# A change to a kernel

A Trainium2 kernel in raw Bass. Each change is traced through the code before it is run; then its result is given, and at the end why.

## The inputs

From the reference program:

~~~python
D_MODEL = 1024
BATCH = 1
SEQ = 1024
DEPTH = 1
M_WIDTH = D_MODEL // 2
M_HEADS = 4
M_HEAD_DIM = M_WIDTH // M_HEADS
M_CHUNK = 64
M_CONV = 4
N_WIDTH = D_MODEL - M_WIDTH
N_HEADS = 8
N_KV_GROUPS = 2
N_HEAD_DIM = N_WIDTH // N_HEADS
KV_WIDTH = N_KV_GROUPS * N_HEAD_DIM
CMP_BLOCK = 32
CMP_STRIDE = 16
CMP_HIDDEN = 2 * N_HEAD_DIM
SLC_BLOCK = 64
SLC_TOPK = 16
WINDOW = 512
NSA_Q_BLOCK = 32
ROPE_THETA = 10000.0
MOE_GROUPS = 4
EXPERTS_PER_GROUP = 8
N_EXPERTS = MOE_GROUPS * EXPERTS_PER_GROUP
TOP_K_IN_GROUP = 2
EXPERT_FF = D_MODEL // 2
MOE_ROW_BLOCK = 128
RMS_EPS = 1e-6
IN_WIDTHS = (M_WIDTH, M_WIDTH, M_WIDTH, M_WIDTH, M_HEADS, M_HEADS, N_WIDTH, KV_WIDTH, KV_WIDTH, KV_WIDTH, KV_WIDTH, KV_WIDTH, KV_WIDTH, 3 * N_HEADS)
IN_WIDTH = sum(IN_WIDTHS)
kernel_name = 'hybrid_mlstm_nsa_hmoe_block'
~~~

The reference program's inputs, by name, type and shape:

~~~text
x: float32 [1, 1024, 1024]
c: float32 [1, 1024]
positions: int32 [1, 1024]
ada_w: float32 [1, 1024, 6144]
ada_b: float32 [1, 6144]
norm_mix_pre: float32 [1, 1024]
norm_mix_post: float32 [1, 1024]
norm_ffn_pre: float32 [1, 1024]
norm_ffn_post: float32 [1, 1024]
w_in: float32 [1, 1024, 3360]
mlstm_conv_w: float32 [1, 4, 1024]
mlstm_gate_b: float32 [1, 8]
mlstm_head_norm: float32 [1, 512]
cmp_pe_k: float32 [1, 32, 64]
cmp_w1_k: float32 [1, 2048, 128]
cmp_w2_k: float32 [1, 128, 64]
cmp_pe_v: float32 [1, 32, 64]
cmp_w1_v: float32 [1, 2048, 128]
cmp_w2_v: float32 [1, 128, 64]
w_out: float32 [1, 1024, 1024]
router_grp_w: float32 [1, 1024, 4]
router_grp_b: float32 [1, 4]
router_exp_w: float32 [1, 1024, 32]
router_exp_b: float32 [1, 32]
expert_w1: float32 [1, 32, 1024, 512]
expert_w3: float32 [1, 32, 1024, 512]
expert_w2: float32 [1, 32, 512, 1024]
~~~

## The kernel

This version passes the check below. Parts that the changes do not touch are left out, as marked.

~~~python
from contextlib import ExitStack
import numpy as np
import concourse.bass as bass
from concourse import mybir
F32 = mybir.dt.float32
I32 = mybir.dt.int32
BF16 = mybir.dt.bfloat16
ALU = mybir.AluOpType
ACT = mybir.ActivationFunctionType
AX = mybir.AxisListType
P = 128
S = D = 1024
# ... lines 13 to 22 left out
NE = 32
NOV = 24
NB = 57
# ... lines 26 to 30 left out
MKT = 12294
# ... lines 32 to 34 left out
QT = RING0 + 8192
KSL, KWN, KCT = QT + 4096, QT + 5120, QT + 6144
VV = QT + 8224
MQT = VV + 2048
YM = MQT + 4096
SMALL = YM + 4096
WORDS = 53200
MH_SCALE = float(np.float32(P ** -0.5))
TWO_PI = 2 * np.pi
PI2_MID = float(np.round((TWO_PI - 6.28125) * 2 ** 21) / 2 ** 21)
PI2 = (6.28125, PI2_MID, TWO_PI - 6.28125 - PI2_MID)
PI_IN = 3.1415925
ROUND = 1.5 * 2 ** 23
# ... lines 48 to 69 stand in the diff
    fills[SLOT_OF[u]] += 1
    FILLS[u] = 16 * fills[SLOT_OF[u]]
OVER_SLOT = [[SLOT_OF[USES[len(LOADS) - NS + 3 * s + j]] for j in range(3)] for s in range(2)]
OVER_FILLS = [[16 * fills[j] for j in slots] for slots in OVER_SLOT]
# ... lines 74 to 80 stand in the diff
    jobs += [("tok", t) for t in range(NT)] + [("kwn", c) for c in range(CH)] + ["gT"]
    for j in range(4):
        jobs += [("q", j, c) for c in range(CH)] + [("ada", 4)] * (j == 2)
    jobs += ["gcol", ("ada", 5)] + [(n, c) for n in ("kc", "ksl", "vc") for c in range(CH)] + [("ada", 6)]
    for j in range(4):
        jobs += [("mq", j, c) for c in range(CH)] + [("ada", 6 + j)] * (j > 0)
    for j in range(4):
        jobs += [("mk", j, c) for c in range(CH)] + [("ada", 10 + j)] * (j < 2)
    jobs += [("chid", 0), ("chid", 1), "kcmp", "vcmp"]
    jobs += [("mv", t) for t in range(NT)]
    jobs += [("S", 0), ("kr", 0)]
    for c in range(NT):
        jobs += [("mo", c)]
# ... lines 94 to 98 left out
        before = [("xT2", t - 1, 0), ("xT2", t - 1, 1)] if t else []
# ... lines 100 to 102 left out
    return {n: i for i, n in enumerate(jobs)}
def ring_items(d):
# ... lines 105 to 108 left out
    piece = lambda col, at, w: (col, 0, w_in[:, :, at:at + w])
# ... lines 110 to 118 left out
    items.append((2, [(2048 * a, 0, d["cmp_w1_" + n].rearrange("(k p) n -> p k n", p=P)) for a, n in enumerate("kv")]))
# ... lines 120 to 125 left out
def build(nc, d, out):
    JOB = job_list()
    ITEMS = ring_items(d)
    with ExitStack() as ctx:
        def sem(name):
            return ctx.enter_context(nc.semaphore(name))
        arena = ctx.enter_context(nc.sbuf_tensor("arena", [P, WORDS], F32))
        ps = ctx.enter_context(nc.psum_tensor("ps", [P, 8, 512], F32))
        def view(at, *shape, parts=P):
            n = int(np.prod(shape))
            v = arena[0:parts, at:at + n]
# ... lines 137 to 142 left out
        def tiny(*shape, parts=P, dt=F32):
            at = small[0]
            small[0] += int(np.prod(shape))
            assert small[0] <= WORDS
            v = view(at, *shape, parts=parts)
# ... lines 148 to 169 left out
        at = [RING0]
        def temp(*shape):
            v = view(at[0], *shape)
            at[0] += int(np.prod(shape))
            assert at[0] <= RING0 + 4096
# ... lines 175 to 192 left out
        ada_sum = [view(at_, 4, 512) for at_ in (CONV, YM + 2048, YM + 2048)]
# ... lines 194 to 241 left out
        act_step, dve_step, pool_step = sem("act_step"), sem("dve_step"), sem("pool_step")
# ... lines 243 to 267 left out
        iota_b, iota128 = view(MKT + 10604, NB), view(MKT + 10476, P)
        iota32, iota8, iota4 = view(MKT + 10388, NE), view(MKT + 10420, 8), view(MKT + 10428, 4)
# ... lines 270 to 272 left out
        key_bias, pos_id = view(MKT + 10664, NE), view(MKT + 10700, 1)
        lane_hot = view(RING0, NT * P).bitcast(BF16).rearrange("p (n l) -> p n l", l=P)
        tok_hot = view(RING0 + 2 * NT * P, 2 * NT * NB).bitcast(BF16).rearrange("p (n a b) -> p n a b", a=2, b=NB)
# ... lines 276 to 282 left out
        row_tok = tiny(NB, dt=I32)
        block_tab = tiny(32, parts=1, dt=I32)
        expert_at = tiny(1, dt=I32)
        ra = [RING0 + 3456]
        def route(*shape, dt=F32):
            v = view(ra[0], *shape)
            ra[0] += int(np.prod(shape))
            assert ra[0] <= RING0 + 8192
            return v if dt is F32 else v.bitcast(dt)
        mg, sg_, ig, m1, i1, m2, i2, e2 = (route(NT) for _ in range(8))
        dg, eqg, ohg = route(NT, 4), route(NT, 4), route(NT, 4)
        lin, eqe, cand, oh1, oh2 = (route(NT, 8) for _ in range(5))
        prod = route(NT, 4, 8)
        hot2 = route(2, NT * NE)
        hot = [hot2[:, k, :].rearrange("p (t g e) -> p t g e", g=4, e=8) for k in range(2)]
        rank, slot, far = (route(NT, NE) for _ in range(3))
        hots = route(NT * NE // 2).bitcast(BF16).rearrange("p (t e) -> p t e", e=NE)
        tile_part = route(NB)
        counts = route(NE, NT)
        picked = view(RING0 + 1024, 2, NT * NE)
# ... lines 303 to 309 stand in the diff
        ov_cmp = route(NOV, NE)
        tabf = route(32)
        lane_i, blk_i = route(2, NT, dt=I32), route(2, NT, dt=I32)
        lane_f, blk_f = route(2, NT), route(2, NT)
        w_up = [view(at_, KT, FF) for at_ in SLOT]
        w_down = [view(at_, 4, D) for at_ in SLOT]
        xg = [view(RING0 + D * i, D) for i in range(2)]
        xgT = [view(RING0 + D * (2 + i), KT, P) for i in range(2)]
        yo = [view(RING0 + D * (4 + i), D) for i in range(2)]
        act1 = [view(RING0 + D * 6 + 512 * i, FF) for i in range(2)]
        hid_e = [view(RING0 + D * 7 + 512 * i, FF) for i in range(2)]
        hid_T = [view(VV + 512 * i, 4 * P) for i in range(2)]
        idx_col = [tiny(1, dt=I32) for _ in range(2)]
        sum_g, rs_g = tiny(2), tiny(2)
        assert small[0] <= late_end
        NG = NT
        NACC = 4
        x2_slot = SLOT_OF[(1, NQ - 1)]
# ... lines 328 to 336 left out
        d_y = nc.dram_tensor("d_y", (NB * P, D), F32).ap()
# ... lines 338 to 349 left out
        idx_ready = [sem(f"idx_ready{i}") for i in range(2)]
        xg_in = [sem(f"xg_in{i}") for i in range(2)]
        xg_turned, xgT_ready = sem("xg_turned"), sem("xgT_ready")
        up_half, up_done, silu_done, hid_done = sem("up_half"), sem("up_done"), sem("silu_done"), sem("hid_done")
        hid_turned, hidT_ready = sem("hid_turned"), sem("hidT_ready")
        down_done, yo_ready = sem("down_done"), sem("yo_ready")
        y_stored = [sem(f"y_stored{i}") for i in range(2)]
        table_ready = sem("table_ready")
# ... lines 358 to 404 left out
        def scores_during(t, kind, b, n_blocks):
# ... lines 406 to 408 left out
            return [n for j, n in enumerate(ahead) if j * spread // len(ahead) == b]
# ... lines 410 to 412 left out
        for i, (t, kind, b) in enumerate(steps):
# ... lines 414 to 416 left out
            first = [n for n in now if after and n[0:2] == after[0:2]]
            for n in first:
# ... lines 419 to 421 left out
            for n in now:
                if n not in first:
# ... lines 424 to 454 left out
        for i, (slot_, pieces) in enumerate(ITEMS):
# ... lines 456 to 464 left out
            def link(ins):
                count[0] += 1
                ins.then_inc(step, 1)
                eng.wait_ge(step, count[0])
            return link
        block = ctx.enter_context(nc.Block())
# ... lines 471 to 474 left out
        def _(sp):
# ... lines 476 to 500 left out
            with nc.allow_non_contiguous_dma(reason="small gate weights and columns, once"):
                for a, n in enumerate("kv"):
# ... lines 503 to 530 left out
            sp.dma_start(shift_f, d_mod[1].rearrange("(p k) -> p k", p=P)).then_inc(mod_hop, 16)
            sp.wait_ge(pool_const, 3)
            for b in range(NB):
                r = 0 if b >= NE else rows_of(b)
                if r < P:
                    sp.dma_start(d_y[b * P + r:(b + 1) * P, :].rearrange("p (a n) -> p a n", a=4),
                                 zero_row[r:P, :].unsqueeze(1).broadcast_to([P - r, 4, 256])).then_inc(y_zeroed, 16)
            sp.wait_ge(stage_end["D"], 4)
            def load_weight(j, n, e):
                src = d[f"expert_w{n}"][bass.ds(e, 1)]
                if n == 2:
                    sp.dma_start(w_down[j], src.rearrange("a (k p) n -> p (a k) n", p=P)).then_inc(w_in[j], 16)
                else:
# ... lines 544 to 552 stand in the diff
                    sp.wait_ge(up_done, q + 1)
                else:
                    sp.wait_ge(down_done, q + 1)
            for t in range(2):
                sp.dma_start(xt[t], d["x"][t * P:(t + 1) * P, :]).then_inc(xt_in[t], 16)
            for v in range(5):
                load_static(v)
            for t in range(NT):
                sp.wait_ge(x2_done, t + 1)
                to = out[t * P:(t + 1) * P, :] if t < NACC else d_x2[(t - NACC) * P:(t - NACC + 1) * P, :]
                sp.dma_start(to, xt[t % 2]).then_inc(x2_stored[t % 2], 16)
                sp.wait_ge(xn2_done, t + 1)
                sp.dma_start(d_xn[t * P:(t + 1) * P, :], xn2[t % 2]).then_inc(xn_stored[t % 2], 16)
                if t + 2 < NT:
                    sp.wait_ge(x2_stored[t % 2], 16 * (t // 2) + 16)
                    sp.wait_ge(psum_ready, JOB[("xT2", t, 1)] + 1)
                    sp.dma_start(xt[t % 2], d["x"][(t + 2) * P:(t + 3) * P, :]).then_inc(xt_in[t % 2], 16)
                if t == NT - 2:
                    sp.wait_ge(psum_ready, JOB[("yT", NT - 1, 1)] + 1)
                    load_static(5)
                    load_static(6)
            sp.wait_ge(psum_ready, JOB[("xT2", NT - 1, 1)] + 1)
            for s in range(2):
                sp.wait_ge(x2_stored[s], 16 * NT // 2)
            load_static(7)
            for s in range(2):
# ... lines 579 to 610 stand in the diff
                sp.wait_ge(g_done, t + 1)
                sp.dma_start(out[t * P:(t + 1) * P, :], y1[t]).then_inc(out_stored, 16)
            sp.wait_ge(out_stored, 16 * (NT - NACC))
        @block.gpsimd
        def _(pool):
            link = chain(pool, pool_step)
            link(nc.gpsimd.memset(ident, 0.0))
            link(nc.gpsimd.affine_select(out=ident, in_=ident, compare_op=ALU.not_equal, fill=1.0, base=0,
                                         pattern=[[-1, P]], channel_multiplier=1))
            link(nc.gpsimd.tensor_copy(ident_b, ident))
            link(nc.gpsimd.memset(k_pair, 0.0))
            link(nc.gpsimd.memset(v_pair, 0.0))
            link(nc.gpsimd.memset(cmask, 0.0))
# ... lines 624 to 652 left out
                nc.gpsimd.affine_select(out=m, in_=m, compare_op=ALU.is_ge, fill=NEG, base=0,
                                        pattern=[[-1, P]], channel_multiplier=1)
            nc.gpsimd.affine_select(out=mask_w[:, 0:P], in_=mask_w[:, 0:P], compare_op=ALU.is_gt, fill=NEG, base=0,
                                    pattern=[[1, P]], channel_multiplier=-1)
            end_stage(pool, "C")
            nc.gpsimd.memset(zero_row, 0.0).then_inc(pool_const, 1)
            link(nc.gpsimd.memset(ones_sq, 1.0))
            link(nc.gpsimd.memset(ones_b, 1.0))
            link(nc.gpsimd.memset(lower, 0.0))
            link(nc.gpsimd.affine_select(out=lower, in_=lower, compare_op=ALU.is_gt, fill=-1.0, base=0,
                                         pattern=[[1, P]], channel_multiplier=-1))
            for v_, n_, b_ in ((iota32, NE, 0), (iota8, 8, 0), (iota4, 4, 0), (iota8m, 8, -64), (iota4m, 4, -64),
                               (iota_o, NOV, 0), (iota_b, NB, 0), (iota128, P, 0)):
# ... lines 666 to 673 stand in the diff
                for k in range(4):
                    w = ring[n][:, k, :]
                    nc.gpsimd.tensor_scalar(w, w, cols[:, 88 + k:89 + k], None, ALU.mult).then_inc(wout_scaled, 1)
            pool.wait_ge(y_zeroed, 16 * (NB - CAP_STEPS[0]))
            end_stage(pool, "D")
            for s in range(2):
                pool.wait_ge(xn_stored[s], 16 * NT // 2)
            end_stage(pool, "E")
            def gather_rows(q):
                rows, place = STEP_ROWS[q], ORDER[q]
                if q >= 2:
                    pool.wait_ge(xg_turned, q - 1)
                pool.indirect_dma_start(xg[q % 2][0:rows, :], None, d_xn,
                                        bass.IndirectOffsetOnAxis(ap=row_tok[0:rows, place:place + 1], axis=0),
                                        bounds_check=S - 1, oob_is_err=False).then_inc(xg_in[q % 2], 16)
# ... lines 689 to 708 stand in the diff
                for k, y in enumerate((y1, y2)):
                    pool.indirect_dma_start(y[t], None, d_y,
                                            bass.IndirectOffsetOnAxis(ap=dest[:, k, t:t + 1], axis=0)).then_inc(y_in[t], 16)
            def add_to_residual(t):
                pool.wait_ge(g_done, t + 1)
                pool.dma_start(out[t * P:(t + 1) * P, :], y1[t], accum_op=ALU.add).then_inc(out_added, 16)
            for t in range(NT - 2):
                gather_results(t)
            for t in range(NACC):
                add_to_residual(t)
                if NT - 2 + t < NT:
                    gather_results(NT - 2 + t)
            pool.wait_ge(out_added, 16 * NACC)
        @block.scalar
        def _(act):
# ... lines 724 to 804 left out
            for i, n in enumerate(("mq", "mk")):
# ... lines 806 to 875 left out
            for e in EVENTS:
                if e[0] == "scores":
# ... lines 878 to 884 left out
                    else:
                        n = key_count(t, kind)
                        for g in range(2):
                            act.wait_ge(row_max, u + g + 1)
                            p_ = probs[kind][g][h][:, 0:n]
                            nc.scalar.activation(p_, p_, ACT.Exp, scale=-1.0, bias=nmax[:, (u + g) % 8:(u + g) % 8 + 1],
                                                 accum_out=sums[:, t % 2, "csw".index(kind), 2 * h + g:2 * h + g + 1])\
# ... lines 892 to 894 left out
                if e[0] == "out_copy":
# ... lines 896 to 899 left out
                    nc.scalar.copy(out_T["sw".index(kind)], ps[:, 6, :]).then_inc(out_copied, 1)
# ... lines 901 to 938 left out
            def gated(q, s, rows):
                act.wait_ge(up_half, q + 1)
                for width in parts_of(rows):
                    if width == P:
                        last = nc.scalar.activation(act1[s], ps[:, 2, :], ACT.Silu)
                    elif width == 64:
                        last = nc.scalar.activation(act1[s][64:128, :], ps[0:64, 2, :], ACT.Silu)
                    else:
                        last = nc.scalar.activation(hid_e[s][64:128, 0:256], ps[0:64, 3, 0:256], ACT.Silu)
                last.then_inc(silu_done, 1)
            def store(q, s, rows, place):
                act.wait_ge(yo_ready, q + 1)
                to = d_y[bass.ds(P * place, P), :]
                for width in parts_of(rows):
                    if width == P:
                        for n in range(2):
                            act.dma_start(to[64 * n:64 * n + 64, :], yo[s][64 * n:64 * n + 64, :]).then_inc(y_stored[s], 16)
                    elif width == 64:
                        for n in range(2):
                            act.dma_start(to[0:64, 512 * n:512 * n + 512], yo[s][64 * n:64 * n + 64, 0:512]).then_inc(y_stored[s], 16)
                    else:
                        for n in range(4):
                            act.dma_start(to[rows - 32:rows, 256 * n:256 * n + 256], yo[s][32 * n:32 * n + 32, 512:768])\
                               .then_inc(y_stored[s], 16)
            for q in range(NQ):
                gated(q, q % 2, STEP_ROWS[q])
                if q:
                    store(q - 1, (q - 1) % 2, STEP_ROWS[q - 1], ORDER[q - 1])
# ... lines 967 to 979 stand in the diff
            act.sem_inc(store_seen, 1)
            act.drain().then_inc(stage_f, 1)
            act.wait_ge(stage_f, 4)
            def scale_first(t):
                act.wait_ge(y_in[t], 32)
                nc.scalar.activation(y1[t], y1[t], ACT.Copy, scale=gates2[:, 0, t:t + 1]).then_inc(g_scaled, 1)
            scale_first(0)
            for t in range(NT):
                if t + 1 < NT:
                    scale_first(t + 1)
                act.wait_ge(g_added, t + 1)
                if t >= 2:
# ... lines 992 to 997 left out
        def _(pe):
            def last_of(ins):
                ins.then_inc(psum_ready, 1)
            def item(i):
# ... lines 1002 to 1012 left out
            def modulation_rows(i):
                b = claim(pe, ("adam", i))
                w = item(IT_ADA[i])
# ... lines 1016 to 1052 left out
            def tokens(name, w, at_col, width, t):
                b = claim(pe, name)
                for k in range(KT):
                    if name == ("tok", 0) and k in ON_DVE:
                        pe.wait_ge(hT_dve, ON_DVE.index(k) + 1)
                    elif name == ("tok", 0):
                        pe.wait_ge(hT_act, ON_ACT.index(k) + 1)
# ... lines 1060 to 1062 left out
            w = item(IT_KWN)
# ... lines 1064 to 1071 left out
            w = item(IT_NQ)
# ... lines 1073 to 1079 left out
            for n, a in enumerate((u_, dec_, em_, wp_)):
# ... lines 1081 to 1083 left out
            w = item(IT_KC)
            for n, at_ in (("kc", 0), ("ksl", 256), ("vc", 128)):
                for c in range(CH):
                    features((n, c), lambda k: w[:, k, at_:at_ + P], c)
            last_of(modulation(claim(pe, ("ada", 6)), 6, 0))
            for i, (n, it) in enumerate((("mq", IT_MQ), ("mk", IT_MK))):
                w = item(it)
# ... lines 1091 to 1097 left out
            item(IT_CMP)
# ... lines 1099 to 1117 left out
            w = item(IT_MV)
# ... lines 1119 to 1143 left out
            w_gate = item(IT_MO)
# ... lines 1145 to 1166 left out
            for e in EVENTS:
                if e[0] == "scores":
# ... lines 1169 to 1180 left out
                    else:
                        src = kslT if kind == "s" else kwnT
                        first, n = P * key_blocks(t, kind)[0], key_count(t, kind)
                        for i, at_ in enumerate(range(0, n, 512)):
                            w = min(512, n - at_)
                            for g in range(2):
                                half = slice(HD * g, HD * g + HD)
                                b = ps[:, banks[g * len(banks) // 2 + i], 0:w]
                                last = nc.tensor.matmul(b, qT[half, h, at_t], src[half, first + at_:first + at_ + w],
# ... lines 1190 to 1208 left out
                if e[0] == "values":
# ... lines 1210 to 1219 left out
                    else:
                        k = "sw".index(kind)
# ... lines 1222 to 1244 left out
            def e_turn(t):
                for n, y in enumerate((ym, yn)):
# ... lines 1247 to 1296 left out
            for n in range(2 * NT):
                if n % 4 == 0:
                    pe.wait_ge(slots_hot, n // 4 + 1)
                last = nc.tensor.matmul(b[:, 0:2 * NB], lane_hot[:, n, :], tok_hot[:, n].rearrange("p a b -> p (a b)"),
# ... lines 1301 to 1303 left out
            def f_turn(q, s, rows, landed, first=False):
                pe.wait_ge(xg_in[s], 16 * landed)
                if not first:
                    pe.wait_ge(xgT_ready, q)
                for k in range(KT):
                    last = nc.tensor.transpose(turned_at(k, rows), xg[s][0:rows, k::KT], ident[0:rows, 0:rows])
                last.then_inc(xg_turned, 1)
            def f_up(q, s, rows, slots, loaded):
                pe.wait_ge(xgT_ready, q + 1)
                if rows == P:
                    for n in range(2):
                        pe.wait_ge(w_in[slots[n]], loaded[n])
                        for k in range(KT):
                            last = nc.tensor.matmul(ps[:, 2 + n, :], xgT[s][:, k, :], w_up[slots[n]][:, k, :],
                                                    start=(k == 0), stop=(k == KT - 1))
                        last.then_inc((up_half, up_done)[n], 1)
                    return
                for n in range(2):
                    pe.wait_ge(w_in[slots[n]], loaded[n])
                for width in parts_of(rows):
                    lo, span = rows - 32 if width == 32 else 0, 512 * width // 64
                    for k in range(KT):
                        for j in range(P // width):
                            n, at_ = span * j // 512, span * j % 512
                            last = nc.tensor.matmul(ps[width * j:width * j + width, 2 if width == 64 else 3, 0:span],
                                                    xgT[s][:, k, lo:lo + width], w_up[slots[n]][:, k, at_:at_ + span],
                                                    start=(k == 0), stop=(k == KT - 1))
                            if k == KT - 1 and at_ + span == 512 and width == parts_of(rows)[-1]:
                                last.then_inc((up_half, up_done)[n], 1)
            def f_turn_hidden(q, s, rows):
# ... lines 1334 to 1339 left out
                if rows % 64:
                    at_ = 4 * (rows - 32)
                    for k in range(2):
                        last = nc.tensor.transpose(ps[:, 4 + s, at_ + 64 * k:at_ + 64 * k + 64], act1[s][0:64, P * k:P * k + P],
                                                   ident[0:64, 0:64])
                last.then_inc(hid_turned, 1)
            def f_down(q, s, rows, slot, loaded, first=False):
                pe.wait_ge(hidT_ready, q + 1)
                pe.wait_ge(w_in[slot], loaded)
                if not first:
                    pe.wait_ge(yo_ready, q)
                for width in parts_of(rows):
                    for k in range(4):
                        if width == 32:
                            at_ = 4 * (rows - 32) + 64 * (k % 2) + 32 * (k // 2)
                        else:
                            at_ = width * k
                        span = min(512, D * width // P)
                        for j in range(D // span):
                            if width == P:
                                dst = ps[:, 6 + j, :]
                            else:
                                dst = ps[width * j:width * j + width, 6 if width == 64 else 7, 0:span]
                            last = nc.tensor.matmul(dst, hid_T[s][:, at_:at_ + width], w_down[slot][:, k, span * j:span * j + span],
# ... lines 1364 to 1370 stand in the diff
            def static_down(q):
                slot, loaded = place_of(2, q)
                f_down(q, q % 2, STEP_ROWS[q], slot, loaded, q == 0)
            f_turn(0, 0, STEP_ROWS[0], 1, True)
            for q in range(NQ):
                static_up(q)
                if q + 1 < NQ:
                    f_turn(q + 1, (q + 1) % 2, STEP_ROWS[q + 1], (q + 1) // 2 + 1)
                if q:
                    static_down(q - 1)
# ... lines 1381 to 1399 stand in the diff
            link = chain(dve, dve_step)
            V = nc.vector
            V.memset(ones, 1.0)
            link(V.memset(eps_col, EPS))
            b = ready(dve, "vec")
            read(V.tensor_copy(cols, b[:, 0:124]), "vec")
            was_read(dve, "vec")
            for c in range(CH):
                dve.wait_ge(sq_done, 4 * c + 4)
                V.tensor_scalar(rstd[:, 4 * c:4 * c + 4], sum_sq[:, 4 * c:4 * c + 4], 1.0 / D, EPS,
                                ALU.mult, ALU.add).then_inc(norm_ms, 1)
                dve.wait_ge(norm_sqrt, c + 1)
# ... lines 1412 to 1431 left out
            V.tensor_reduce(one_of_32, ident[:, 0::32], AX.X, ALU.add).then_inc(one_ready, 1)
# ... lines 1433 to 1448 left out
            for n, (dst, turn, back) in enumerate(((sin, 0.0, 0.0), (cos, 0.25, float(np.pi / 2)))):
                link(V.tensor_scalar(turns, ang, 1.0 / TWO_PI, turn, ALU.mult, ALU.add))
                link(V.tensor_scalar(turns, turns, ROUND, None, ALU.add))
                link(V.tensor_scalar(turns, turns, ROUND, None, ALU.subtract))
# ... lines 1453 to 1498 left out
            link(V.scalar_tensor_tensor(g_f, g_f, 0.0, t_a, ALU.min, ALU.subtract))
            link(V.tensor_tensor_scan(decay_b, ones_r, g_f, 0.0, ALU.mult, ALU.add))
            link(V.tensor_tensor(u_, g_i, decay_b, ALU.subtract))
# ... lines 1502 to 1515 left out
            link(V.tensor_tensor(gm32, hop[:, 0:1], m_new, ALU.subtract))
            link(V.scalar_tensor_tensor(em_, mx, -1.0, decay_b, ALU.mult, ALU.subtract))
# ... lines 1518 to 1532 left out
            for i, n in enumerate(("mq", "mk")):
# ... lines 1534 to 1616 left out
            for e in EVENTS:
                if e[0] == "scores":
# ... lines 1619 to 1621 left out
                    if kind == "c":
# ... lines 1623 to 1625 left out
                        link(V.tensor_reduce(nmax_c, b, AX.X, ALU.max, negate=True))
# ... lines 1627 to 1645 left out
                if e[0] == "turn" and e[2] == "c":
                    t = e[1]
                    dve.wait_ge(probs_ready, UNIT[(t, "c", None)] + 1)
                    link(V.tensor_reduce(sums[:, t % 2, 0, :], probs_c.rearrange("p h g n -> p (h g) n"), AX.X, ALU.add))
# ... lines 1650 to 1681 left out
            for i, dst in enumerate((gm_row, gf_row)):
# ... lines 1683 to 1737 left out
            def first_hot(onehot, index, values, best, eq, scratch, n, io, iom):
                link(V.tensor_reduce(best, values, AX.X, ALU.max))
                link(V.tensor_tensor(eq, values, over_last(best, n), ALU.is_equal))
                link(V.scalar_tensor_tensor(scratch, eq, -64.0, io.unsqueeze(1).broadcast_to([P, NT, n]), ALU.mult, ALU.add))
                link(V.tensor_reduce(index, scratch, AX.X, ALU.min))
                link(V.tensor_tensor(onehot, iom.unsqueeze(1).broadcast_to([P, NT, n]), over_last(index, n), ALU.is_equal))
            first_hot(ohg, ig, lg, mg, eqg, dg, 4, iota4, iota4m)
            link(V.tensor_tensor(dg, lg, over_last(mg, 4), ALU.subtract))
            link(V.tensor_tensor(prod, le, ohg.unsqueeze(3).broadcast_to([P, NT, 4, 8]), ALU.mult))
            link(V.tensor_reduce(lin, prod.rearrange("p t g e -> p t e g"), AX.X, ALU.add))
# ... lines 1748 to 1750 left out
            V.tensor_tensor(e2, m2, m1, ALU.subtract).then_inc(exp_args, 1)
            for k, oh in enumerate((oh1, oh2)):
# ... lines 1753 to 1755 left out
            V.tensor_tensor(hots, h0, h1_, ALU.add).then_inc(hots_ready, 1)
            dve.wait_ge(exps_done, 2)
            link(V.tensor_reduce(sg_, dg, AX.X, ALU.add))
            link(V.scalar_tensor_tensor(sg_, e2, 1.0, sg_, ALU.add, ALU.mult))
            link(V.reciprocal(gates2[:, 0, :], sg_))
            link(V.tensor_tensor(gates2[:, 1, :], gates2[:, 0, :], e2, ALU.mult))
            V.memset(ones32, 1.0)
            link(V.memset(segment, 1.0))
            link(V.memset(segment[:, :, 0], 0.0))
            b = ready(dve, "rank")
            link(V.tensor_copy(counts, b[:, 256:512].rearrange("p (t e) -> p e t", e=NE)))
            link(V.tensor_tensor_scan(run_sum.rearrange("p e t -> p (e t)"), segment.rearrange("p e t -> p (e t)"),
                                      counts.rearrange("p e t -> p (e t)"), 0.0, ALU.mult, ALU.add))
# ... lines 1769 to 1782 stand in the diff
            link(V.tensor_scalar(cap, shrink, -32.0, float(P), ALU.mult, ALU.add))
            link(V.tensor_tensor(excess, total_, cap, ALU.subtract))
            link(V.tensor_scalar(over_i, excess, 0.0, float(P - 1), ALU.max, ALU.add))
            link(V.tensor_single_scalar(over_i, over_i, 7, ALU.logical_shift_right))
            link(V.tensor_copy(over, over_i))
            link(V.tensor_tensor(over, over, top, ALU.max))
            link(V.tensor_tensor(over_top, over, top, ALU.mult))
            link(V.tensor_tensor(over, over, not_top, ALU.mult))
            link(V.tensor_reduce(n_top, over_top, AX.X, ALU.add))
            link(V.tensor_tensor_scan(over_inc, ones32, over, 0.0, ALU.mult, ALU.add))
            link(V.tensor_tensor(jump, over_inc, over, ALU.subtract))
            link(V.scalar_tensor_tensor(jump, jump, n_top, not_top, ALU.add, ALU.mult))
            link(V.scalar_tensor_tensor(jump, jump, float(NE), place, ALU.add, ALU.subtract))
            V.scalar_tensor_tensor(jump, jump, float(P), cap, ALU.mult, ALU.subtract)
            link(V.tensor_scalar(base, place, float(P), None, ALU.mult))
# ... lines 1798 to 1803 left out
            link(V.tensor_reduce(dest_f.rearrange("p k t -> p (k t)"), picked.rearrange("p k (t e) -> p (k t) e", e=NE), AX.X, ALU.add))
# ... lines 1805 to 1810 left out
            link(V.tensor_tensor(tok_hot[:, :, 1, :], iota_b.unsqueeze(1).broadcast_to([P, 2 * NT, NB]),
                                 blk_n.unsqueeze(2).broadcast_to([P, 2 * NT, NB]), ALU.is_equal))
            V.tensor_tensor(tok_hot[:, :, 0, :], tok_hot[:, :, 1, :], tile_no.unsqueeze(2).broadcast_to([P, 2 * NT, NB]),
# ... lines 1814 to 1816 left out
            for n in range(0, 2 * NT, 4):
                V.tensor_tensor(lane_hot[:, n:n + 4, :], iota128.unsqueeze(1).broadcast_to([P, 4, P]),
                                lane_n[:, n:n + 4].unsqueeze(2).broadcast_to([P, 4, P]), ALU.is_equal).then_inc(slots_hot, 1)
            link(V.scalar_tensor_tensor(own, place, pos_id, iota32, ALU.is_equal, ALU.mult))
            link(V.tensor_reduce(own_sum, own, AX.X, ALU.add))
            V.tensor_copy(expert_at, own_sum)
            b = ready(dve, "table")
            link(V.tensor_scalar(tile_part, b[:, 0:NB], float(P), float(2 * S), ALU.mult, ALU.add))
            read(V.tensor_tensor(row_tok, b[:, NB:2 * NB], tile_part, ALU.add), "table")
# ... lines 1826 to 1828 left out
            first = lambda v: v[0:1, :]
            link(V.tensor_scalar(own[0:1, 0:NOV], first(iota_o), n_top[0:1, :], None, ALU.subtract))
            link(V.tensor_tensor(first(top), first(top), first(iota32), ALU.mult))
            link(V.tensor_reduce(top_id[0:1, :], first(top), AX.X, ALU.add))
            link(V.tensor_tensor(ov_cmp[0:1], one(over_inc, 1), own[0:1, 0:NOV].unsqueeze(2).broadcast_to([1, NOV, NE]), ALU.is_le))
            link(V.tensor_reduce(tabf[0:1, 0:NOV], ov_cmp[0:1], AX.X, ALU.add))
            link(V.tensor_scalar(tabf[0:1, 0:NOV], tabf[0:1, 0:NOV], float(NE - 1), None, ALU.min))
            link(V.tensor_scalar(own[0:1, 0:NOV], own[0:1, 0:NOV], 0.0, None, ALU.is_lt))
            link(V.scalar_tensor_tensor(tabf[0:1, 0:NOV], own[0:1, 0:NOV], top_id[0:1, :], tabf[0:1, 0:NOV], ALU.mult, ALU.add))
            link(V.tensor_scalar(tabf[0:1, 28:29], over_inc[0:1, NE - 1:NE], n_top[0:1, :], float(NE - 1), ALU.add, ALU.add))
            V.tensor_copy(block_tab, tabf[0:1, :]).then_inc(table_ready, 1)
            def f_turned(q, s, rows, first=False):
                dve.wait_ge(xg_turned, q + 1)
                if not first:
                    dve.wait_ge(up_done, q - 1)
# ... lines 1844 to 1846 left out
            def hidden(q, s, rows):
                dve.wait_ge(silu_done, q + 1)
                dve.wait_ge(up_done, q + 1)
# ... lines 1850 to 1857 left out
            def hidden_turned(q, s, rows, first=False):
                dve.wait_ge(hid_turned, q + 1)
                if not first:
                    dve.wait_ge(down_done, q - 1)
                V.tensor_copy(hid_T[s][:, 0:4 * rows], ps[:, 4 + s, 0:4 * rows]).then_inc(hidT_ready, 1)
            def result(q, s, rows, stored):
                dve.wait_ge(down_done, q + 1)
                if stored is not None:
                    dve.wait_ge(y_stored[s], stored)
                lo, hi = {P: (0, D), 96: (0, 768), 64: (0, 512), 32: (512, 768)}[rows]
                V.tensor_copy(yo[s][:, lo:hi], ps[:, 6:8, :].rearrange("p a b -> p (a b)")[:, lo:hi]).then_inc(yo_ready, 1)
            def static_result(q):
                result(q, q % 2, STEP_ROWS[q], STORES[q] if q >= 2 else None)
            dve.wait_ge(mod_hop, 64)
            f_turned(0, 0, STEP_ROWS[0], True)
            for q in range(NQ):
                hidden(q, q % 2, STEP_ROWS[q])
                if q + 1 < NQ:
                    f_turned(q + 1, (q + 1) % 2, STEP_ROWS[q + 1], q + 1 < 2)
                if q:
                    static_result(q - 1)
# ... lines 1879 to 1895 stand in the diff
                dve.wait_ge(g_scaled, t + 1)
                a = y1[t]
                V.scalar_tensor_tensor(a, y2[t], gates2[:, 1, t:t + 1], a, ALU.mult, ALU.add).then_inc(g_added, 1)
            add_experts(0)
            for t in range(NT):
                if t + 1 < NT:
                    add_experts(t + 1)
                a, rs = y1[t], rs_g[:, t % 2:t % 2 + 1]
                dve.wait_ge(g_sqrt, t + 1)
                link(V.reciprocal(rs, rs))
                if t < NACC:
                    V.scalar_tensor_tensor(a, a, rs, gf_row, ALU.mult, ALU.mult).then_inc(g_done, 1)
# ... lines 1908 to 1928 left out
~~~

## The check

Each version is built for the chip and then run in the instruction-level simulator with its race detector on. The run must end, and the outputs must be finite and agree with the reference within bounds. A version can fail by a data race, a semaphore race, a deadlock, NaN or inf, wrong values, a read of memory that it has not written, or a refusal by the build. The simulator fills memory that was never written with NaN and refuses most reads of bytes that still belong to an earlier tile.

## Change 1, to the kernel above

~~~diff
--- before.py
+++ after.py
@@ -48,22 +48,35 @@
 XN = MQT
 SLOT = [0, 4096, 8192, QT, QT + 4096, MQT, YM, MKT, MKT + 4096, MKT + 8192]
 NS = 10
-ORDER = [0, 27, 1, 28, 2, 29, 14, 7, 3, 30, 15, 8, 16, 17, 4, 9, 18, 19, 10, 20, 5, 21, 11, 22, 32, 23, 12, 6, 24, 25, 13, 26, 31]
+PINNED = (0, 16, 31)
+ORDER = [0, 27, 1, 28, 2, 29, 14, 7, 30, 15, 8, 16, 3, 32, 17, 9, 18, 19, 4, 10, 20, 21, 5, 11, 22, 23, 12, 6, 24, 25, 13, 26, 31]
 NQ = len(ORDER)
+TWICE = ORDER.index(3)
+assert ORDER[TWICE + 1] == NE
 CAP_STEPS = (7, 14, 27)
+ROUNDS, PER = 3, 8
 def rows_of(place):
     return P if place == NE else P - 32 * sum(place >= c for c in CAP_STEPS)
 def parts_of(rows):
     return {P: (P,), 96: (64, 32), 64: (64,), 32: (32,)}[rows]
 STEP_ROWS = [rows_of(place) for place in ORDER]
+def loaded_for(q):
+    return TWICE if q == TWICE + 1 else q
 def weight_uses():
-    uses = []
+    first, last = [], []
     for q in range(NQ):
-        uses += [(1, q), (3, q)] + [(2, q - 1)] * (q > 0)
-    return uses + [(2, NQ - 1)]
-USES = weight_uses()
+        if q != TWICE + 1:
+            first += [(1, q), (3, q)]
+        if q != TWICE:
+            last += [(1, loaded_for(q)), (3, loaded_for(q))]
+        if q and q - 1 != TWICE + 1:
+            first += [(2, q - 1)]
+        if q and q - 1 != TWICE:
+            last += [(2, loaded_for(q - 1))]
+    return first + [(2, NQ - 1)], last + [(2, NQ - 1)]
+NEEDS, USES = weight_uses()
 EARLY = [(n, q) for q in range(NQ) if ORDER[q] < 3 for n in (1, 3, 2)]
-LOADS = EARLY + [u for u in USES if u not in EARLY]
+LOADS = EARLY + [u for u in NEEDS if u not in EARLY]
 SLOT_OF, FILLS, fills = {}, {}, [0] * NS
 for v, u in enumerate(LOADS):
     SLOT_OF[u] = v if v < NS else SLOT_OF[USES[v - NS]]
@@ -74,7 +87,6 @@
 STORES = [0, 0]
 for rows in STEP_ROWS:
     STORES.append(STORES[-2] + sum({P: 32, 64: 32, 32: 64}[width] for width in parts_of(rows)))
-LOAD_AT = {item: v for v, item in enumerate(LOADS)}
 def job_list():
     jobs = ["vec"] + [("hT", 0, k) for k in range(KT)] + [("adam", 0)] + [("hT", 1, k) for k in range(4)]
     jobs += [("adam", 1)] + [("hT", 1, k) for k in range(4, KT)] + [("adam", 2), ("adam", 3), "ada03"]
@@ -303,7 +315,7 @@
         segment, run_sum = view(RING0 + 2944, NE, NT), view(RING0 + 3200, NE, NT)
         key, place, shrink, cap, excess, over, over_inc, base, jump, ones32, own = (route(NE) for _ in range(11))
         top, not_top, over_top = (route(NE) for _ in range(3))
-        best_key, n_top, top_id = route(1), route(1), route(1)
+        n_top, top_id = route(1), route(1)
         over_i = route(NE, dt=I32)
         dest_f = route(2, NT)
         own_sum = route(1)
@@ -544,9 +556,10 @@
                     sp.dma_start(w_up[j], src.rearrange("a (p k) n -> p (a k) n", p=P)).then_inc(w_in[j], 16)
             def load_static(v):
                 n, q = LOADS[v]
-                load_weight(SLOT_OF[LOADS[v]], n, ORDER[q])
+                load_weight(SLOT_OF[LOADS[v]], n, PINNED[ORDER[q]])
             def slot_free(use):
                 n, q = use
+                q += q == TWICE
                 if n == 1:
                     sp.wait_ge(up_half, q + 1)
                 elif n == 3:
@@ -579,32 +592,30 @@
                 sp.wait_ge(xn_stored[s], 16 * NT // 2)
             load_static(8)
             sp.wait_ge(stage_end["E"], 4)
-            sp.wait_ge(table_ready, 1)
             for v in range(NS - 1, len(LOADS)):
                 n, q = LOADS[v]
                 place = ORDER[q]
-                at = block_tab[0:1, 0:1] if place == NE else expert_at[place:place + 1, 0:1]
-                e = sp.value_load(at, min_val=0, max_val=NE - 1)
+                e = sp.value_load(expert_at[place:place + 1, 0:1], min_val=0, max_val=NE - 1)
                 if v >= NS:
                     slot_free(USES[v - NS])
                 load_weight(SLOT_OF[LOADS[v]], n, e)
             def load_over(i, s):
-                e = sp.value_load(block_tab[0:1, bass.ds(2 * i + s + 1, 1)], min_val=0, max_val=NE - 1)
-                sp.wait_ge(down_done, 2 * i + NQ - 3 + s)
+                e = sp.value_load(block_tab[0:1, bass.ds(PER * i + s + 1, 1)], min_val=0, max_val=NE - 1)
+                sp.wait_ge(down_done, PER * i + NQ - 3 + s)
                 sp.sem_inc(idx_seen, 1)
-                sp.wait_ge(up_done, 2 * i + NQ - 1 + s)
+                sp.wait_ge(up_done, PER * i + NQ - 1 + s)
                 sp.sem_inc(idx_seen, 1)
-                load_weight(OVER_SLOT[s][0], 1, e)
-                load_weight(OVER_SLOT[s][1], 3, e)
-                sp.wait_ge(down_done, 2 * i + NQ - 1 + s)
+                load_weight(OVER_SLOT[s % 2][0], 1, e)
+                load_weight(OVER_SLOT[s % 2][1], 3, e)
+                sp.wait_ge(down_done, PER * i + NQ - 1 + s)
                 sp.sem_inc(idx_seen, 1)
-                load_weight(OVER_SLOT[s][2], 2, e)
+                load_weight(OVER_SLOT[s % 2][2], 2, e)
+            sp.wait_ge(table_ready, 1)
             sp_blocks = sp.value_load(block_tab[0:1, 28:29], min_val=NE, max_val=NB)
-            with sp.Fori(0, (NB - NE) // 2) as i:
-                with sp.If(2 * i + NE < sp_blocks):
-                    load_over(i, 0)
-                    with sp.If(2 * i + NE + 1 < sp_blocks):
-                        load_over(i, 1)
+            with sp.Fori(0, ROUNDS) as i, ExitStack() as rest:
+                for s in range(PER):
+                    rest.enter_context(sp.If(PER * i + NE + s < sp_blocks))
+                    load_over(i, s)
             sp.wait_ge(up_done, NQ)
             sp.dma_start(x2_back, d_x2.rearrange("(t p) n -> p t n", p=P)).then_inc(x2_in, 16)
             for t in range(NACC, NT):
@@ -666,8 +677,8 @@
                 nc.gpsimd.iota(v_, [[1, n_]], base=b_, channel_multiplier=0, allow_small_or_imprecise_dtypes=True)
             nc.gpsimd.iota(pos_id, [[0, 1]], base=0, channel_multiplier=1, allow_small_or_imprecise_dtypes=True)
             link(nc.gpsimd.iota(key_bias, [[-1, NE]], base=NE - 1, channel_multiplier=0, allow_small_or_imprecise_dtypes=True))
-            for e in range(3):
-                nc.gpsimd.memset(key_bias[:, e:e + 1], float(1000000 * (3 - e) + NE - 1 - e))
+            for at_, e in enumerate(PINNED):
+                nc.gpsimd.memset(key_bias[:, e:e + 1], float(1000000 * (3 - at_) + NE - 1 - e))
             nc.gpsimd.iota(tile_no, [[0, 2], [1, NT]], base=-2 * NT, channel_multiplier=0, allow_small_or_imprecise_dtypes=True)
             for n in range(2):
                 pool.wait_ge(ring_in[n], ring_want[IT_WOUT + n])
@@ -689,20 +700,19 @@
             for q in range(NQ):
                 gather_rows(q)
             def gather_over(i, s):
-                pool.wait_ge(xg_turned, 2 * i + NQ - 1 + s)
-                nc.gpsimd.tensor_copy(idx_col[s], row_tok[:, bass.ds(2 * i + NE + 1 + s, 1)]).then_inc(idx_ready[s], 1)
-                pool.wait_ge(idx_ready[s], i + 1)
+                pool.wait_ge(xg_turned, PER * i + NQ - 1 + s)
+                nc.gpsimd.tensor_copy(idx_col[s % 2], row_tok[:, bass.ds(PER * i + NE + 1 + s, 1)]).then_inc(idx_ready[s % 2], 1)
+                pool.wait_ge(idx_ready[s % 2], PER // 2 * i + s // 2 + 1)
                 pool.sem_inc(idx_seen, 1)
                 pool.indirect_dma_start(xg[(NQ + s) % 2], None, d_xn,
-                                        bass.IndirectOffsetOnAxis(ap=idx_col[s], axis=0),
+                                        bass.IndirectOffsetOnAxis(ap=idx_col[s % 2], axis=0),
                                         bounds_check=S - 1, oob_is_err=False).then_inc(xg_in[(NQ + s) % 2], 16)
             pool.wait_ge(table_ready, 1)
             p_blocks = pool.value_load(block_tab[0:1, 28:29], min_val=NE, max_val=NB)
-            with pool.Fori(0, (NB - NE) // 2) as i:
-                with pool.If(2 * i + NE < p_blocks):
-                    gather_over(i, 0)
-                    with pool.If(2 * i + NE + 1 < p_blocks):
-                        gather_over(i, 1)
+            with pool.Fori(0, ROUNDS) as i, ExitStack() as rest:
+                for s in range(PER):
+                    rest.enter_context(pool.If(PER * i + NE + s < p_blocks))
+                    gather_over(i, s)
             pool.drain().then_inc(stage_f, 1)
             pool.wait_ge(stage_f, 4)
             def gather_results(t):
@@ -967,13 +977,11 @@
             store(NQ - 1, (NQ - 1) % 2, STEP_ROWS[NQ - 1], ORDER[NQ - 1])
             act.wait_ge(table_ready, 1)
             a_blocks = act.value_load(block_tab[0:1, 28:29], min_val=NE, max_val=NB)
-            with act.Fori(0, (NB - NE) // 2) as i:
-                with act.If(2 * i + NE < a_blocks):
-                    gated(2 * i + NQ, NQ % 2, P)
-                    store(2 * i + NQ, NQ % 2, P, 2 * i + NE + 1)
-                    with act.If(2 * i + NE + 1 < a_blocks):
-                        gated(2 * i + NQ + 1, (NQ + 1) % 2, P)
-                        store(2 * i + NQ + 1, (NQ + 1) % 2, P, 2 * i + NE + 2)
+            with act.Fori(0, ROUNDS) as i, ExitStack() as rest:
+                for s in range(PER):
+                    rest.enter_context(act.If(PER * i + NE + s < a_blocks))
+                    gated(PER * i + NQ + s, (NQ + s) % 2, P)
+                    store(PER * i + NQ + s, (NQ + s) % 2, P, PER * i + NE + 1 + s)
             act.wait_ge(y_stored[NQ % 2], 32 * ((a_blocks + 1) // 2) + STORES[NQ] - 16 * NE)
             act.sem_inc(store_seen, 1)
             act.wait_ge(y_stored[(NQ + 1) % 2], 32 * (a_blocks // 2) + STORES[NQ + 1] - 16 * NE)
@@ -1364,7 +1372,7 @@
                                                     start=(k == 0), stop=(k == 3))
                 last.then_inc(down_done, 1)
             def place_of(n, q):
-                return SLOT_OF[(n, q)], FILLS[(n, q)]
+                return SLOT_OF[(n, loaded_for(q))], FILLS[(n, loaded_for(q))]
             def static_up(q):
                 places = [place_of(n, q) for n in (1, 3)]
                 f_up(q, q % 2, STEP_ROWS[q], [j for j, _ in places], [w for _, w in places])
@@ -1381,19 +1389,19 @@
                 f_turn_hidden(q, q % 2, STEP_ROWS[q])
             static_down(NQ - 1)
             def over_block(i, s):
-                q, slots, b = 2 * i + NQ + s, OVER_SLOT[s], (NQ + s) % 2
-                loaded = [16 * i + 16 + n for n in OVER_FILLS[s]]
-                f_turn(q, b, P, i + (NQ + s) // 2 + 1)
+                q, slots, b = PER * i + NQ + s, OVER_SLOT[s % 2], (NQ + s) % 2
+                nth = PER // 2 * i + s // 2
+                loaded = [16 * nth + 16 + n for n in OVER_FILLS[s % 2]]
+                f_turn(q, b, P, PER // 2 * i + (NQ + s) // 2 + 1)
                 f_up(q, b, P, slots[0:2], loaded[0:2])
                 f_turn_hidden(q, b, P)
                 f_down(q, b, P, slots[2], loaded[2])
             pe.wait_ge(table_ready, 1)
             e_blocks = pe.value_load(block_tab[0:1, 28:29], min_val=NE, max_val=NB)
-            with pe.Fori(0, (NB - NE) // 2) as i:
-                with pe.If(2 * i + NE < e_blocks):
-                    over_block(i, 0)
-                    with pe.If(2 * i + NE + 1 < e_blocks):
-                        over_block(i, 1)
+            with pe.Fori(0, ROUNDS) as i, ExitStack() as rest:
+                for s in range(PER):
+                    rest.enter_context(pe.If(PER * i + NE + s < e_blocks))
+                    over_block(i, s)
             pe.drain().then_inc(stage_f, 1)
         @block.vector
         def _(dve):
@@ -1769,14 +1777,12 @@
             total_ = run_sum[:, :, NT - 1]
             read(V.tensor_tensor(rank, b[:, 0:256].rearrange("p (t e) -> p t e", e=NE), run_sum.rearrange("p e t -> p t e"),
                                  ALU.add), "rank")
-            link(V.scalar_tensor_tensor(key, total_, float(NE), iota32, ALU.mult, ALU.subtract))
-            link(V.tensor_reduce(best_key, key, AX.X, ALU.max))
-            link(V.tensor_scalar(not_top, key, best_key, None, ALU.is_lt))
-            link(V.tensor_scalar(top, key, best_key, None, ALU.is_equal))
             link(V.scalar_tensor_tensor(key, total_, float(NE), key_bias, ALU.mult, ALU.add))
             link(V.tensor_tensor(pair_cmp, key.unsqueeze(2).broadcast_to([P, NE, NE]), key.unsqueeze(1).broadcast_to([P, NE, NE]),
                                  ALU.is_lt))
             link(V.tensor_reduce(place, pair_cmp, AX.X, ALU.add))
+            V.tensor_scalar(top, place, 3.0, None, ALU.is_equal)
+            V.tensor_scalar(not_top, place, 3.0, None, ALU.not_equal)
             link(V.tensor_scalar(shrink, place, float(CAP_STEPS[0]), None, ALU.is_ge))
             link(V.scalar_tensor_tensor(shrink, place, float(CAP_STEPS[1]), shrink, ALU.is_ge, ALU.add))
             link(V.scalar_tensor_tensor(shrink, place, float(CAP_STEPS[2]), shrink, ALU.is_ge, ALU.add))
@@ -1879,17 +1885,16 @@
                 hidden_turned(q, q % 2, STEP_ROWS[q], q < 2)
             static_result(NQ - 1)
             def over_block(i, s):
-                q, b = 2 * i + NQ + s, (NQ + s) % 2
+                q, b = PER * i + NQ + s, (NQ + s) % 2
                 f_turned(q, b, P)
                 hidden(q, b, P)
                 hidden_turned(q, b, P)
-                result(q, b, P, 32 * i + STORES[NQ + s])
+                result(q, b, P, 16 * PER * i + 32 * (s // 2) + STORES[NQ + s % 2])
             v_blocks = dve.value_load(block_tab[0:1, 28:29], min_val=NE, max_val=NB)
-            with dve.Fori(0, (NB - NE) // 2) as i:
-                with dve.If(2 * i + NE < v_blocks):
-                    over_block(i, 0)
-                    with dve.If(2 * i + NE + 1 < v_blocks):
-                        over_block(i, 1)
+            with dve.Fori(0, ROUNDS) as i, ExitStack() as rest:
+                for s in range(PER):
+                    rest.enter_context(dve.If(PER * i + NE + s < v_blocks))
+                    over_block(i, s)
             dve.drain().then_inc(stage_f, 1)
             dve.wait_ge(stage_f, 4)
             def add_experts(t):
~~~

### Trace

1. Hunks in the diff's order.
 - Constants: `PINNED`, new `ORDER`, `TWICE`, `ROUNDS, PER = 3, 8`, and `weight_uses` returning a first-use list and a last-use list. These drive `SLOT_OF`, `FILLS` and `LOADS`.
 - `LOAD_AT` and `best_key` are dropped.
 - `load_static` loads `PINNED[...]`, and `slot_free` shifts step TWICE by one.
 - SP: `sp.wait_ge(table_ready, 1)` moves from before the static loads to after them, and every static load takes `expert_at`. The overflow loops become 3 rounds of 8 nested Ifs.
 - Pool: the `key_bias` memsets and `gather_over` change. ACT, PE and DVE get the same loop form.
 - DVE: `top`/`not_top` come from `place` equal to 3.

2. ORDER. It has 33 entries with places 0..32 once each; index 12 is 3 and index 13 is 32, so the assert holds. Pinned places 0, 1, 2 stand at q = 0, 2, 4, giving nine EARLY loads.

3. Do the two lists agree in length? Each has 32 × 3 = 96 entries. Last uses: (2,10) is 34, (2,11) is 35, (1,12) and (3,12) are 36 and 37, (1,14) and (3,14) are 38 and 39, (2,12) is 40. First needs: (1,12) 35, (3,12) 36, (2,11) 37, (2,12) 38, (1,14) 39, (3,14) 40. From 41 on the lists coincide, ending at (2,32) = 95.

4. Can a load wait for a release that needs that load? Load v waits for `USES[v - NS]`.
 - v = 10 is (3,1) after (1,0); v = 12 is (1,3) after (1,1).
 - v = 46 is (2,15) after `USES[36]` = (1,12), released by `up_half` 14 at step 13.
 - v = 50 is (1,18) after (2,12), released by `down_done` 14.
 Each release precedes the need by at least a step. `q += q == TWICE` supplies the 14, so the shared weights survive step 13. PE asks for the same fill count at 12 and 13 through `loaded_for`.

5. Placement. Keys of 0, 16, 31 exceed 3e6, 2e6, 1e6, while any other key is at most 2048·32 + 31 = 65567. So their places are 0, 1, 2, matching `PINNED[ORDER[q]]`. Place 3 is the largest remaining expert; `over` is raised to at least 1 there, its first overflow block is 32, and step 13 uses the same weights as step 12. The values agree. `top` is written without a link, but the `not_top` link follows on the same engine and completes later.

6. Overflow counts.
 - PE `landed`: s = 0 gives 33//2 + 1 = 17, after 16 odd static fills. s = 1 gives 18 after 17 even ones. i = 1, s = 0 gives 4 + 17 = 21, the fifth use.
 - Weights: `nth` = 4i + s//2, so s = 2 is the second fill of its parity; i = 2, s = 7 gives nth = 11, the twelfth.
 - `idx_ready`: 4i + s//2 + 1, consistent.
 - `result`: 128i + 32(s//2) + STORES of that parity, with two stores of 16 per block. ACT's final waits still count by parity.
 - `idx_col[s % 2]`: rewriting waits for `xg_turned` NQ−1+k, which means block k−2 has been gathered and turned.
 - `load_over` for block 0 takes the slots of USES[86..88] = (1,30), (3,30), (2,29), released by up_done 32 and down_done 32. Block k later waits for `up_done` NQ−1+k, past block k−2.
 The last trip is block 24, table index 24, inside the 32 words. The ExitStack closes its Ifs before the Fori ends. These counts hold.

7. Step 13 now gathers 128 rows into `xg[1]`, where earlier odd steps had at most 96. Are lanes 96..127 unwritten if indices are out of bounds? `xg[1]` is RING0+1024..2048, and `picked` at RING0+1024 covers part of it. The rest was ring weight space, whose load lines are partly left out; the earlier order had the same case at its q = 27. No fault is shown.

8. The moved wait. What did `table_ready` protect besides `block_tab`? First, `expert_at`: `V.tensor_copy(expert_at, own_sum)` stands before the `row_tok` write. Pool's `gather_rows` reads `row_tok` after only `end_stage(pool, "E")`, so the DVE's E signal has to come after that write. `expert_at` is thereby also covered for SP's `stage_end["E"]` wait, provided the helper's unseen completion signal is sound.

9. Second, what bytes do those loads write? The loop starts at v = NS − 1 = 9. LOADS[9] is (1,1), since (1,0) and (3,0) are EARLY. `SLOT_OF` is 9 and `SLOT[9]` is MKT+8192. `w_up` is KT × FF = 8 × 512 = 4096 words, so the DMA writes MKT+8192 to MKT+12288 on all 128 partitions. As v < NS, `slot_free` is not called.

10. Who still uses that range? `iota32` is `view(MKT + 10388, NE)`, inside it; `iota8`, `iota4`, `iota_b`, `key_bias` and `pos_id` are there too. After the `row_tok` write the DVE runs `link(V.tensor_tensor(first(top), first(top), first(iota32), ALU.mult))`. It also reads `first(iota_o)`, whose address is left out. Only after all these does `V.tensor_copy(block_tab, tabf[0:1, :]).then_inc(table_ready, 1)` come.

11. Could the DVE's E signal come after the `iota32` read, so that the stage wait covers it? From `first = lambda` through `table_ready` the lines are printed and hold no `end_stage`. The rest up to `f_turned(0, ...)` is helper definitions and `dve.wait_ge(mod_hop, 64)`. The gathers that `f_turned(0)` needs come after Pool's E stage, so a DVE signal later than that would hang. The signal therefore sits in the three left-out lines 1826 to 1828, ahead of the `iota32` read.

12. Does anything else order SP's load 9 after that read? SP goes `stage_end["E"]` ≥ 4, `value_load` of `expert_at[27]`, DMA. No semaphore from the DVE's table part is awaited. The old order had `table_ready` exactly there. The Trainium skill's overview states that engines run in parallel and synchronize only through semaphores. The write over `iota32` and the DVE's read of partition 0 are unordered. The next load, v = 10, waits for `up_half` 1, whose chain passes through DVE's `f_turned(0)`, after the table part in program order; only load 9 is exposed.

13. Consequence. If the weights land first, `top_id` is formed from weight bits and the table may name a wrong expert. If they land later, values are right but the pair remains unordered. The detector judges ordering, so this is met whichever way the timing falls.

14. Weighing: the list arithmetic, slots, overflow counts and selection of `top` hold. The removed gate leaves SP's first dynamic weight load racing with the DVE's read of `iota32` in slot 9's bytes. It does not depend on overflow blocks, and no hang or build refusal appears before it. The forecast is a data race in SBUF, with wrong values only as its possible sequel.

Verdict before the run: it fails with a data race (chance of passing: 6 in 100).

### Result

The version failed with a data race.

~~~text
RaceCondition: Single-core race (core 0)
WRITE(arena) without proper synchronization with prior op READ(arena) which is DVE instruction #930, but this WRITE is only synchronized with DVE instructions through #928. The current op is SDMA packets on HWDGE queue of SP (qSPDynamicHW) engines 0,1,2,3,4,5,6,7,8,9,10,11,12,13,14,15 (#150 on engine 0).
Prior Instruction I-11543 : DVE TensorScalarPtr wait:S[dve_step]>=290 out=[dt.float32@arena_set+30847:[[53200, 1], [1, 24]]] in=[dt.float32@arena_set+22634:[[53200, 1], [1, 24]], dt.float32@arena_set+30975:[[53200, 1], [1, 1]]] op0=AluOpType.subtract reverse0=False op1=AluOpType.bypass reverse1=False apply_transpose=False is_tensor_scalar_addr=False is_scalar_tensor_tensor=False is_tensor_tensor_scan=False negate_second_output=False  update:S[dve_step]++1
Current Instruction I-277 :  SP DMACopy out=[dt.float32@arena_set+20486:[[53200, 128], [1, 4096]], R64[SP_bcreg0_lo:SP_bcreg0_hi]] in=[dt.float32@expert_w1_set:R[SP_tmp_275][[4096, 128], [1, 4096]], R64[SP_bcreg0_lo:SP_bcreg0_hi]] queue=qSPDynamicHW mode=Copy oob_is_err=True cce_op=AluOpType.bypass single_packet=False ant_dge_precooked=True  update:S[w_in9]+=16
Prior Instruction Traceback:
  File
~~~

## Trying a fix

Steps 9 to 12 found this. The current DMA is load 9's 4096 words at arena+20486; DVE #930 reads 24 words at arena+22634 (`iota_o`), synchronized only through #928. The repair needs `table_ready` before load 9, which also covers the later `iota32` read.

~~~diff
--- before.py
+++ after.py
@@ -593,4 +593,5 @@
             load_static(8)
             sp.wait_ge(stage_end["E"], 4)
+            sp.wait_ge(table_ready, 1)
             for v in range(NS - 1, len(LOADS)):
                 n, q = LOADS[v]
@@ -611,5 +612,4 @@
                 sp.sem_inc(idx_seen, 1)
                 load_weight(OVER_SLOT[s % 2][2], 2, e)
-            sp.wait_ge(table_ready, 1)
             sp_blocks = sp.value_load(block_tab[0:1, 28:29], min_val=NE, max_val=NB)
             with sp.Fori(0, ROUNDS) as i, ExitStack() as rest:
~~~

`table_ready` is raised by the DVE's last table write, after the reads of `iota_o` and `iota32`, so load 9 is ordered behind both, and the later read of `block_tab` stays covered. The DVE raises it before needing any dynamic weight, so no cycle appears. The remaining risk is a second fault behind the first: a count in the eight-block rounds, or a left-out line that depends on the changed slots. The recounted sums hold, so passing is likely. Chance of passing: 85 in 100.

The patched version passed the check.

The run confirms the repair in the simulator; the patched version was not run on a chip. Waiting for `table_ready` before load 9 cures the fault and restores the order used before the change. It gives up the overlap of that load with the DVE's table writing and keeps the rest of the change. Dropping the later wait was not tested alone, though SP has passed the same wait by then. The try says that the repair needs `table_ready`; that is too strict, since a wait by SP before load 9 for any signal that the DVE raises after its `iota_o` and `iota32` reads have completed would order the same pairs.

## Why change 1 failed

The rule that decides the case comes from the Trainium skill's overview: engines are ordered only through semaphores, and unsynced access to the same memory is a real hazard. Before the change, SP's wait for `table_ready` ahead of the loop ordered load 9 behind the DVE's table part. A chip could therefore read weights as `iota_o` or `iota32` and build a wrong block table (not run).

The trace in hindsight. The cause is the real one, and steps 9 to 12 decided it. The message names the `iota_o` read, the instruction directly before the `link` on `iota32` that the trace followed; step 10 had left that address open, and 22634 settles it as MKT + 10340. Step 11 inferred that the E signal lies in left-out lines ahead of these reads, and "only synchronized with DVE instructions through #928" agrees. Step 8 leaned on the unseen stage helper. Step 7's doubt about stale rows rested partly on left-out lines; the patched version passes with that code unchanged. Step 5 says that the key of expert 31 exceeds 1e6; with no rows it is exactly 1000000, which still ranks it above the unpinned experts. Its sentence on the link is false: `not_top` carries no link in the new code. `top` and `not_top` are both written bare, and the first link after them is on the `shrink` write. Neither point touches the verdict.

To carry over. When a wait is moved below a loop of loads because the loads no longer read the table it announces, compute the address range that each load writes, and check that every other engine's read or write of those bytes is still ordered against the load by the waits that remain. A load issued without a slot wait, into bytes that still hold another engine's constants, is the first to check.
